# A change to a kernel

A Trainium2 kernel in raw Bass. Each change is traced through the code before it is run; then its result is given, and at the end why.

## The inputs

From the reference program:

~~~python
D_MODEL = 1024
BATCH = 1
SEQ = 128
DEPTH = 2
DEC_BATCH = 1
DEC_SEQ = 512
PAST_LEN = 256
GRID_W = 64
MLA_HEADS = D_MODEL // 128
MLA_NOPE = 64
MLA_ROPE = 32
MLA_V = 64
MLA_Q_RANK = 384
MLA_KV_RANK = 256
ROPE_BASE = 10000.0
Q_BLOCK = 128
HG_HEADS = D_MODEL // 256
HG_DK = 64
HG_DV = 64
HG_CHUNK = 16
HG_Z_CLIP = 60.0
MASK_NEG = -1e30
RW_HEADS = D_MODEL // 256
RW_HD = 64
RW_W_RANK = 64
RW_A_RANK = 64
RW_G_RANK = 128
RW_GN_EPS = 64e-5
N_EXPERTS = 16
EXPERT_FF = 1024
EC_FACTOR = 2
MLA_WIDTH = MLA_HEADS * MLA_V
HG_KW = HG_HEADS * HG_DK
HG_WIDTH = HG_HEADS * HG_DV
RW_WIDTH = RW_HEADS * RW_HD
MIX_WIDTH = MLA_WIDTH + HG_WIDTH + RW_WIDTH
MLA_COLS = MLA_Q_RANK + MLA_KV_RANK + MLA_ROPE
HG_COLS = 3 * HG_KW + 2 * HG_WIDTH
RW_COLS = 3 * RW_WIDTH + 2 * RW_W_RANK + 2 * RW_A_RANK + RW_G_RANK
IN_COLS = MLA_COLS + HG_COLS + RW_COLS
DEEPNORM_ALPHA = (2 * DEPTH) ** 0.25
DEEPNORM_BETA = (8 * DEPTH) ** -0.25
LN_EPS = 1e-5
RMS_EPS = 1e-6
~~~

The reference program's inputs, by name, type and shape:

~~~text
x_prompt: float32 [1, 128, 1024]
x_sample: float32 [1, 512, 1024]
cache_ckv: float32 [1, 2, 256, 256]
cache_krope: float32 [1, 2, 256, 32]
state_hgrn: float32 [1, 2, 2, 4, 64, 64]
state_rwkv: float32 [1, 2, 2, 4, 64, 64]
c: float32 [1, 1024]
c_ctx: float32 [1024]
ada_w: float32 [2, 1024, 6144]
ada_b: float32 [2, 6144]
w_in: float32 [2, 1024, 3104]
mla_q_norm: float32 [2, 384]
mla_w_uq: float32 [2, 384, 768]
mla_kv_norm: float32 [2, 256]
mla_w_ukv: float32 [2, 256, 1024]
hg_lb_logits: float32 [2, 2, 256]
hg_norm: float32 [2, 256]
rw_mu: float32 [2, 2, 1152]
rw_w0: float32 [2, 2, 256]
rw_w2: float32 [2, 2, 64, 256]
rw_a0: float32 [2, 2, 256]
rw_a2: float32 [2, 2, 64, 256]
rw_g2: float32 [2, 128, 256]
rw_k_k: float32 [2, 256]
rw_k_a: float32 [2, 256]
rw_r_k: float32 [2, 256]
rw_gn_w: float32 [2, 256]
rw_gn_b: float32 [2, 256]
w_out: float32 [2, 1024, 1024]
ln_g: float32 [2, 2, 1024]
ln_b: float32 [2, 2, 1024]
router: float32 [2, 1024, 16]
ex_w1: float32 [2, 16, 1024, 1024]
ex_w3: float32 [2, 16, 1024, 1024]
ex_w2: float32 [2, 16, 1024, 1024]
~~~

## The kernel

This version passes the check below. Parts that the changes do not touch are left out, as marked.

~~~python
from contextlib import ExitStack
import numpy as np
import concourse.bass as bass
from concourse import mybir
F32 = mybir.dt.float32
U32 = mybir.dt.uint32
ALU = mybir.AluOpType
ACT = mybir.ActivationFunctionType
AX = mybir.AxisListType.X
P = 128
DEPTH, DM, NPR, NSM = 2, 1024, 128, 512
NTOK = NPR + NSM
TILES = NTOK // P
KD = DM // P
# ... lines 15 to 20 left out
HH, HD = 4, 64
HG0 = MLA_COLS
RW0 = HG0 + 5 * HH * HD
NRW = 9
# ... lines 25 to 29 left out
C = 64
NCH = NTOK // C
# ... lines 32 to 36 left out
TOKC = MLA_COLS + HH * HD
HGT = 6
# ... lines 39 to 41 left out
def constants():
# ... lines 43 to 46 left out
    for j in range(LV):
# ... lines 48 to 50 left out
        m[1, j + 1] = m[0, j + 1].T
# ... lines 52 to 55 left out
    a, b = np.arange(C)[:, None], np.arange(C)[None, :]
    for d in range(2):
        strict, incl = ((a < b), (a <= b)) if d == 0 else ((a > b), (a >= b))
        for r in range(2):
            rwm[r * C:(r + 1) * C, d, :C] = strict
            rwm[r * C:(r + 1) * C, d, C:] = incl
    bds = m[:, 1:7].sum(1).transpose(2, 0, 1)
    blk = (s // C == t // C).astype(np.float32)
# ... lines 64 to 79 left out
    reset[:, 0, 0::C] = 0
    reset[:, 1, C - 1::C] = 0
    iota = np.broadcast_to(np.arange(NTOK, dtype=np.float32), (P, NTOK))
    base = np.broadcast_to(np.where(np.arange(CAP) < CAPS, NPR, 0).astype(np.float32), (NE, CAP))
    return {
        "ident": np.eye(P, dtype=np.float32), "hgm": hgm, "hgf": hgf, "rwm": rwm.reshape(P, -1), "bds": bds.reshape(P, -1),
        "blk": blk, "rope": rope.reshape(QK, -1), "rot": rot, "reset": reset.reshape(P, -1), "iota": iota,
        "base": base,
    }
PC = {}
_n = 0
for _name, _w in (("qn", 3), ("mu0", 9), ("mu1", 9), ("w0", 4), ("a0", 4), ("kk", 2), ("ka", 2), ("rk", 2),
                   ("hn", 2)):
    PC[_name] = _n
    _n += _w
NPC = _n
def layout(i):
# ... lines 97 to 99 left out
    tch = [HG0 + P * n for n in (0, 1)] + [HG0 + 2 * HH * HD + P * n for n in range(4)] + [RW0 + P * n for n in range(NRW)]
    tch += [HG0 + 4 * HH * HD + P * n for n in (0, 1)]
# ... lines 102 to 104 left out
    out = {
# ... lines 106 to 113 left out
        "lb": f("hg_lb_logits").reshape(DEPTH * 4, P).T,
# ... lines 115 to 118 left out
        "w_wa": np.stack([f("rw_w2"), f("rw_a2")], 1).reshape(DEPTH, 2, P, HH * HD).transpose(0, 2, 1, 3),
        "w_g2": f("rw_g2"),
        "s_hg": f("state_hgrn").reshape(DEPTH, 2, 2, P, HD),
        "s_rw": f("state_rwkv").reshape(DEPTH, 2, HH, HD, HD).transpose(0, 1, 2, 4, 3).reshape(DEPTH, 2, 2, P, HD),
# ... lines 123 to 128 left out
OUTS = [("y_p", (1, NPR, DM)), ("y_s", (1, NSM, DM)), ("n_ckv", (1, DEPTH, NPR, KVR)), ("n_kr", (1, DEPTH, NPR, ROPE)),
        ("n_hg", (1, DEPTH, 2, HH, HD, HD)), ("n_rw", (1, DEPTH, 2, HH, HD, HD))]
# ... lines 131 to 141 left out
    def link(self, ins):
        self.add(ins)
        self.join()
def program(nc, d, o, taps=(), depth=DEPTH, stop=99):
    ctx = ExitStack()
    used = []
    with ctx:
# ... lines 149 to 159 left out
        blk = sb("blk_sb", [P, P])
# ... lines 161 to 172 left out
        ps = ctx.enter_context(nc.psum_tensor("ps", [P, 8, 512], F32))
        mod_d = nc.dram_tensor("mod_d", (2, 6, KD, P), F32, kind="Internal").ap()
        h2_d = nc.dram_tensor("h2_d", (NTOK, DM), F32, kind="Internal").ap()
        def part(at, *shape, rows=P, dt=F32):
            n = int(np.prod(shape))
            v = arena[0:rows, at:at + n]
            if dt != F32:
                v = v.bitcast(dt)
            if len(shape) > 1:
                names = "abcdef"[:len(shape)]
                v = v.rearrange(f"p ({' '.join(names)}) -> p {' '.join(names)}", **dict(zip(names, shape)))
            return v, at + n
        hT, a0 = part(0, KD, NTOK)
        mixT = hT
        hgT, a1 = part(a0, HGT, NTOK)
# ... lines 188 to 197 left out
        S = {n: sem(n) for n in ("ld_const", "tap", "st_y")}
        S.update({n: ctx.enter_context(nc.semaphore(n)) for n in ("ld_x0", "ld_x1") + EXPERT_WEIGHT_SEMS})
        with nc.Block() as block:
# ... lines 201 to 204 left out
            def _(sp):
                for dst, src in ((ident, "ident"), (blk, "blk"), (rot, "rot")):
                    sp.dma_start(dst[:, :], d[src]).then_inc(S["ld_const"], 16)
# ... lines 208 to 225 left out
            def _(dve):
# ... lines 227 to 233 left out
                v.link(nc.vector.reciprocal(tmp[:, 3, :], tmp[:, 3, :]))
# ... lines 235 to 257 left out
        e.rwm, e.bds, e.blk, e.rope, e.rot, e.reset = rwm, bds, blk, rope, rot, reset
        e.scT, e.lball, e.lb, e.oml, e.modc, e.pcol = scT, lball, lb, oml, modc, pcol
        e.prow, e.eps, e.ps, e.mod_d, e.h2_d, e.part = prow, eps, ps, mod_d, h2_d, part
        e.hT, e.mixT, e.hgT, e.rwT, e.tok, e.gT, e.a0 = hT, mixT, hgT, rwT, tok, gT, a0
# ... lines 262 to 264 left out
        with nc.Fori(0, depth) as l:
# ... lines 266 to 271 left out
            for n, (f, names) in enumerate(PHASES):
# ... lines 273 to 280 left out
            if taps:
                with nc.Block() as block:
                    @block.sync
                    def _(sp):
                        for k, (name, f) in enumerate(taps):
# ... lines 286 to 300 left out
    nc, d, l, S = e.nc, e.d, e.l, e.S
# ... lines 302 to 307 left out
    ps = e.ps
# ... lines 309 to 357 left out
def phase_project(e):
    nc, d, l, S, ps = e.nc, e.d, e.l, e.S, e.ps
# ... lines 360 to 365 left out
    groups += [("T", c, g) for c in range(NT) for g in (1, 0)]
    groups += [("tok", t, s) for t in range(TILES) for s in range(3)]
    with nc.Block() as block:
# ... lines 369 to 378 left out
        def _(pe):
            for n, (kind, a, b) in enumerate(groups):
# ... lines 381 to 385 left out
                if kind == "x":
                    for k in range(4):
                        kk = 4 * b + k
                        i = nc.tensor.transpose(ps[:, n % 8, k * P:(k + 1) * P], e.x[:, a, kk * P:(kk + 1) * P], e.ident[:, :])
                elif kind == "T":
# ... lines 391 to 402 left out
        def place(n):
            kind, a, b = groups[n]
            if kind == "T":
                c0, c1 = (NPR, NTOK) if b else (0, NPR)
                if a < HGT:
                    dst = e.hgT[:, a, c0:c1]
                elif a < HGT + NRW:
                    dst = e.rwT[:, a - HGT, pad_at(c0):pad_at(c0) + c1 - c0]
                else:
                    dst = e.gT[:, a - HGT - NRW, c0:c1]
            else:
                c0, c1 = spans[b]
                dst = e.tok[:, a, c0:c1]
            return dst, ps[:, n % 8, 0:c1 - c0]
        @block.scalar
        def _(act):
            for n in range(0, len(groups), 2):
                act.wait_ge(S["pj_ps"], n + 1)
                kind, a, b = groups[n]
                if kind == "x":
                    g = 1 if a else 0
                    for k in range(4):
                        kk = 4 * b + k
                        i = nc.scalar.activation(e.hT[:, kk, a * P:(a + 1) * P], ps[:, n % 8, k * P:(k + 1) * P], ACT.Identity,
                                                 bias=e.modc[:, g, 0, kk:kk + 1], scale=e.modc[:, g, 1, kk:kk + 1])
                else:
                    dst, src = place(n)
                    i = nc.scalar.activation(dst, src, ACT.Copy)
                i.then_inc(S["pj_act"], 1)
        @block.vector
        def _(dve):
            v = e.chain("dve", dve)
            for col in (0, pad_at(NPR) - 1, PAD - 1):
                v.add(nc.vector.memset(e.rwT[:, :, col:col + 1], 0.0))
            for n in range(1, len(groups), 2):
                dve.wait_ge(S["pj_ps"], n + 1)
                kind, a, b = groups[n]
                if kind == "x":
                    g = 1 if a else 0
                    for k in range(4):
                        kk = 4 * b + k
                        i = nc.vector.tensor_scalar(e.hT[:, kk, a * P:(a + 1) * P], ps[:, n % 8, k * P:(k + 1) * P],
                                                    e.modc[:, g, 1, kk:kk + 1], e.modc[:, g, 0, kk:kk + 1], ALU.mult, ALU.add)
                else:
                    dst, src = place(n)
                    i = nc.vector.tensor_copy(dst, src)
# ... lines 449 to 455 left out
def phase_attention(e):
    nc, d, o, l, S, ps, tok = e.nc, e.d, e.o, e.l, e.S, e.ps, e.tok
# ... lines 458 to 483 left out
    with nc.Block() as block:
        @block.sync
        def _(sp):
            e.clear_last(sp)
            for dst, src in ((uq, d["w_uq"][l]), (uk, d["w_uk"][l]), (uv, d["w_uv"][l]),
                             (cache[:, :, 0:KVR], d["c_ckv"][l].rearrange("(t p) n -> p t n", p=P)),
                             (cache[:, :, KVR:], d["c_kr"][l].rearrange("(t p) n -> p t n", p=P))):
                sp.dma_start(dst, src).then_inc(S["ld_mla"], 16)
# ... lines 492 to 519 left out
        def _(pe):
# ... lines 521 to 582 left out
            for i, (h, t) in enumerate(units):
# ... lines 584 to 609 left out
        def _(act):
            a = e.chain("act", act)
            for t in range(TILES):
                a.add(nc.scalar.activation(pr[:, 0, 0:QR], tok[:, t, 0:QR], ACT.Square, accum_out=st[:, t:t + 1]))
                a.link(nc.scalar.activation(pr[:, 1, 0:KVR], tok[:, t, QR:QR + KVR], ACT.Square,
                                            accum_out=st[:, TILES + t:TILES + t + 1]))
            a.add(nc.scalar.activation(st[:, 0:TILES], st[:, 0:TILES], ACT.Sqrt, bias=e.eps[:, 0:1], scale=1.0 / QR))
            nc.scalar.activation(st[:, TILES:], st[:, TILES:], ACT.Sqrt, bias=e.eps[:, 0:1], scale=1.0 / KVR).then_inc(S["rms"], 1)
            for t in range(TILES):
                act.wait_ge(S["tq_ps"], t + 1)
                for k in range(3):
                    m = nc.scalar.activation(cqT[:, k, t * P:(t + 1) * P], ps[:, 2 * (t % 4), k * P:(k + 1) * P], ACT.Copy,
                                             scale=e.pcol[:, PC["qn"] + k:PC["qn"] + k + 1])
                m.then_inc(S["tq_ev"], 1)
            for t in range(KT):
                act.wait_ge(S["v_ps"], t + 1)
                nc.scalar.activation(V[:, t, :], ps[:, t % 4, :], ACT.Copy).then_inc(S["v_ev"], 1)
            def head_evacuate(h, g):
# ... lines 628 to 631 left out
                if kind[0] == "q":
                    c0, c1 = (NPR, NTOK) if kind == "q_grid" else (0, NPR)
                    m = nc.scalar.activation(QT[:, b, c0:c1], ps[0:QK, 7, 0:c1 - c0], ACT.Copy)
                else:
                    c0, c1 = (NPR + PAST, NKEY) if kind == "k_grid" else (0, NPR + PAST)
                    m = nc.scalar.activation(Kh[0:NOPE, b, c0:c1], ps[0:NOPE, 7, 0:c1 - c0], ACT.Copy)
                m.then_inc(S["qk_free"], 1)
            def exponent(i):
# ... lines 640 to 645 left out
                nc.scalar.activation(pr[:, i % 2, 0:c1 - c0], sc[:, 0:c1 - c0], ACT.Exp, bias=negm[:, i:i + 1], scale=SCALE,
# ... lines 647 to 650 left out
            for i, (h, t) in enumerate(units):
# ... lines 652 to 655 left out
            for t in range(TILES):
                act.wait_ge(S["mo_ps"], t + 1)
                nc.scalar.activation(e.mixT[:, 0:4, t * P:(t + 1) * P], ps[:, t % 4, :].rearrange("p (k n) -> p k n", k=4),
                                     ACT.Copy).then_inc(S["mo_ev"], 1)
            e.done("act", a)
        @block.gpsimd
        def _(pool):
# ... lines 663 to 666 left out
            mu = [e.pcol[:, PC[n]:PC[n] + NRW] for n in ("mu0", "mu1")]
# ... lines 668 to 680 left out
        def _(dve):
            v = e.chain("dve", dve)
            dve.wait_ge(S["rms"], 1)
            v.link(nc.vector.reciprocal(st[:, :], st[:, :]))
# ... lines 685 to 716 left out
            def output(i):
                h, t = units[i]
                dve.wait_ge(S["sc_exp"], i + 1)
                v.link(nc.vector.reciprocal(rinv[:, i:i + 1], rsum[:, i:i + 1]))
# ... lines 721 to 726 left out
            for i, (h, t) in enumerate(units):
# ... lines 728 to 745 left out
def phase_hgrn(e):
    nc, d, o, l, S, ps, tok = e.nc, e.d, e.o, e.l, e.S, e.ps, e.tok
# ... lines 748 to 779 left out
    def levels(eng, c, u):
        t, dr = units[u]
        cols = slice(t * P, (t + 1) * P)
# ... lines 783 to 816 left out
    def bank(g):
        w = 512 if g < 4 else 256
        return ps[:, g, 0:w], slice(512 * g, 512 * g + w)
    with nc.Block() as block:
# ... lines 821 to 835 left out
        def _(act):
            a = e.chain("act", act)
            for i, (c0, c1) in enumerate(parts):
                act.wait_ge(S["hg_z"], i + 1)
                a.add(nc.scalar.activation(kT[:, :, c0:c1], f[:, :, c0:c1], ACT.Sigmoid, scale=-1.0))
                a.join()
                nc.scalar.activation(f[:, :, c0:c1], f[:, :, c0:c1], ACT.Sigmoid).then_inc(S["hg_e"], 1)
                if i == 0:
                    act.wait_ge(S["hg_zero"], 1)
                for b in range(2):
                    r = slice(b * HD, (b + 1) * HD)
# ... lines 847 to 849 left out
            for u, (t, dr) in enumerate(units):
# ... lines 851 to 855 left out
                nc.scalar.activation(KRt[dr], ps[:, 7, 0:2 * P].rearrange("p (a b) -> p a b", a=2), ACT.Copy
# ... lines 857 to 859 left out
            nc.scalar.activation(sq, oT, ACT.Square).then_inc(S["hg_sq"], 1)
            for p in range(2):
                act.wait_ge(S["hg_ss"], p + 1)
                nc.scalar.activation(rs[:, p, :], ps[:, 2 * p:2 * p + 2, :].rearrange("p a b -> p (a b)")[:, 0:NTOK], ACT.Sqrt,
                                     bias=e.eps[:, 0:1], scale=1.0 / HD).then_inc(S["hg_rt"], 1)
            e.done("act", a)
        @block.gpsimd
        def _(pool):
# ... lines 868 to 873 left out
            for u, (t, dr) in enumerate(units):
# ... lines 875 to 888 left out
        def _(pe):
            def scores(u):
                t, dr = units[u]
                cols = slice(t * P, (t + 1) * P)
                def level(hp, j, dst):
                    nc_k = kT[:, 2 * dr + hp, cols] if j == 1 else KL[dr][:, j - 2, hp, :]
                    return nc.tensor.matmul(dst, nc_k, QL[dr][:, j - 1, hp].rearrange("p b n -> p (b n)"), start=True, stop=True)
# ... lines 896 to 912 left out
            def out(u):
# ... lines 914 to 922 left out
                for hp in range(2):
# ... lines 924 to 928 left out
                    for b in range(2):
                        r = slice(b * HD, (b + 1) * HD)
# ... lines 931 to 941 left out
            for u, (t, dr) in enumerate(units):
# ... lines 943 to 951 left out
                if (t, dr) not in last:
                    pe.wait_ge(S["kr_sb"], u + 1)
                    for hh in range(HH):
# ... lines 955 to 960 left out
            for p in range(2):
                nc.tensor.matmul(ps[:, 2 * p, :], e.blk[:, :], sq[:, 0:4, p, :], start=True, stop=True)
                nc.tensor.matmul(ps[:, 2 * p + 1, 0:P], e.blk[:, :], sq[:, 4, p, :], start=True, stop=True
                                 ).then_inc(S["hg_ss"], 1)
        @block.vector
        def _(dve):
# ... lines 967 to 1000 left out
            def state(u):
# ... lines 1002 to 1009 left out
                else:
                    dve.wait_ge(S["ld_hg"], 64)
                    for a in range(2):
                        for b in range(2):
                            r = slice(b * HD, (b + 1) * HD)
# ... lines 1015 to 1024 left out
            for u, (t, dr) in enumerate(units):
                for g in range(NG):
                    dve.wait_ge(S["at_ps"], NG * u + g + 1)
                    if g == 0 and u >= 2:
                        dve.wait_ge(S["oh_ps"], u - 1)
                    src, at = bank(g)
                    m0, m1, rep = ((0, 256, 2), (256, 512, 2))[g % 2] if g < 4 else (512, 576, 4)
                    nc.vector.tensor_tensor(am[:, u % 2, at].rearrange("p (b n) -> p b n", b=rep), src.rearrange("p (b n) -> p b n", b=rep),
                                            hgf[:, dr:dr + 1, m0:m1].to_broadcast([P, rep, m1 - m0]), ALU.mult
                                            ).then_inc(S["at_sb"], 1)
                if dr == 0 and u + 2 < U:
                    nxt = run_levels(u + 2)
                    for _ in range(14):
                        next(nxt)
                if u:
                    collect(u - 1)
                if (t, dr) not in last:
                    state(u)
                if dr == 1 and nxt:
                    for _ in nxt:
                        pass
                    nxt = None
            collect(U - 1)
            dve.wait_ge(S["ou_sb"], U)
            dve.sem_inc(S["hg_o"], 1)
            dve.wait_ge(S["hg_g"], 1)
            tiled = lambda a: a.rearrange("p (t n) -> p t n", t=TILES)
            for p in range(2):
                v.add(nc.vector.scalar_tensor_tensor(tiled(og[:, p, :]), tiled(e.gT[:, p, :]), e.pcol[:, PC["hn"] + p:PC["hn"] + p + 1],
                                                     oT[:, :, p, :], ALU.mult, ALU.mult))
            for p in range(2):
                dve.wait_ge(S["hg_rt"], p + 1)
                v.link(nc.vector.reciprocal(rs[:, p, :], rs[:, p, :]))
# ... lines 1058 to 1064 stand in the diff
    "ro_ev", "dxy_ps", "ls", "m_sb", "mt_ps", "mt_sb", "xy", "xy1",
)
def phase_rwkv(e):
    nc, d, o, l, S, ps = e.nc, e.d, e.o, e.l, e.S, e.ps
    R = slice(0, NTOK)
    HI, LO = slice(C, P), slice(0, C)
    kk, z = e.part(e.a0, 2, NTOK)
    T, z = e.part(z, 3, NTOK)
    assert z <= e.a1
    F = e.rwT[:, :, 0:NTOK]
    KB, z = e.part(e.a2, 4, NCH, 2, C)
    AR, z = e.part(z, 4, 2, NTOK)
    Vc, z = e.part(z, NCH, HH * HD, rows=C)
    VU, z = e.part(z, 2, 8, HD)
    KBt, z = e.part(z, 2, 4, P)
    RH, z = e.part(z, HH, HD)
    Sm, z = e.part(z, 4, 2, HD)
    Sn, z = e.part(z, 4, 2, HD)
    S0, z = e.part(z, 4, HD)
    S0b, z = e.part(z, 4, 2, HD)
    Sfin, z = e.part(z, 4, 2, HD)
    yst0 = z
    Yst, z = e.part(z, 2, TILES, HH, P)
    sq, _ = e.part(yst0, NCH * HH * HD, rows=C)
    Ms, z1 = e.part(e.a0, 2, HH, P)
    Mj, z1 = e.part(z1, 2, 2, HH, P)
    assert z1 <= e.a1
    M, z1 = e.part(e.a0, 2, 8, P)
    So, z1 = e.part(z1, 4, P)
    assert z1 <= e.a1
    X, z1 = e.part(e.a1, 2, HH, P)
    T1, z1 = e.part(z1, 2, HH, P)
    ys, z1 = e.part(e.a1, NCH, HH * HD, rows=C)
    assert z1 <= e.a1 + 4 * PAD
    mid, z = e.part(z, 4, NCH)
    end, z = e.part(z, 4, NCH)
    G, z = e.part(z, 4, NCH)
# ... lines 1102 to 1108 stand in the diff
    DECAY = -float(np.exp(-0.5))
    steps = [(0, 1), (1, 0)] + [(2 + i, NCH - 1 - i) for i in range(NCH - 2)]
    NS = len(steps)
    LVC = 5
    def blockrow(c):
        return slice(C * (c % 2), C * (c % 2) + C)
    first = (True, False) + (True,) * 4 + (False,) * 4
    pc = e.pcol
    def col(name, i):
        return pc[:, PC[name] + i:PC[name] + i + 1]
    def ck(c):
# ... lines 1120 to 1131 stand in the diff
            for dr in range(2):
                for par in range(2):
                    sp.dma_start(o["n_rw"][0, l, dr].rearrange("(a b) v k -> b v a k", a=2)[par],
                                 So[par * HD:(par + 1) * HD, 2 * dr:2 * dr + 2, par * HD:(par + 1) * HD]).then_inc(S["st_rw"], 16)
            sp.wait_ge(S["st_rw"], 64)
        @block.scalar
        def _(act):
            a = e.chain("act", act)
# ... lines 1140 to 1165 stand in the diff
            for t in range(TILES):
                for ln in range(2):
                    act.wait_ge(S["mt_ps"], 2 * t + ln + 1)
                    if t:
                        act.wait_ge(S["mj"], 2 * LVC * t)
                    nc.scalar.activation(Ms[:, ln], ps[:, 6 + ln, :].rearrange("p (a b) -> p a b", a=HH), ACT.Copy
                                         ).then_inc(S["mt_sb"], 1)
                for j in range(LVC):
                    for ln in range(2):
                        act.wait_ge(S["t1_ps"], (LVC * t + j) * 2 + ln + 1)
                        nc.scalar.activation(T1[:, ln], ps[:, 4 + ln, :].rearrange("p (a b) -> p a b", a=HH), ACT.Copy
                                             ).then_inc(S["t1_sb"], 1)
            for s in range(-1, NS):
                if s >= 0:
                    for dr in range(2):
                        act.wait_ge(S["u_ps"], 2 * s + dr + 1)
                        nc.scalar.activation(VU[HI, s % 2, 4 * dr:4 * dr + 4], ps[HI, 5 + dr, 0:4 * HD].rearrange("p (a b) -> p a b", a=4),
                                             ACT.Copy, scale=-1.0).then_inc(S["u_sb"], 1)
                if s + 1 < NS:
                    act.wait_ge(S["kb_ps"], s + 2)
                    nc.scalar.activation(KBt[:, (s + 1) % 2], ps[:, 4, :].rearrange("p (a b) -> p a b", a=4), ACT.Copy
                                         ).then_inc(S["kb_sb"], 1)
            act.wait_ge(S["fin_ps"], 1)
            nc.scalar.activation(So.rearrange("p a b -> p (a b)"), ps[:, 6, :], ACT.Copy).then_inc(S["rw_fin"], 1)
            act.wait_ge(S["gn_c"], 1)
            nc.scalar.activation(sq, ys.rearrange("p a b -> p (a b)"), ACT.Square).then_inc(S["gn_sq"], 1)
            act.wait_ge(S["gn_var"], 1)
            nc.scalar.activation(rs, rs, ACT.Sqrt, bias=e.eps[LO, 2:3], scale=1.0 / HD).then_inc(S["gn_rt"], 1)
            for k in range(2):
                act.wait_ge(S["ro_ps"], k + 1)
                nc.scalar.activation(e.mixT[:, 6 + k, :], ps[:, 2 * k:2 * k + 2, :].rearrange("p a b -> p (a b)")[:, 0:NTOK],
                                     ACT.Copy).then_inc(S["ro_ev"], 1)
            e.done("act", a)
        @block.gpsimd
        def _(pool):
            c = e.chain("pool", pool)
# ... lines 1202 to 1217 stand in the diff
                nc.gpsimd.tensor_scalar(F[:, 6 + p, R], F[:, 6 + p, R], col("rk", p), None, ALU.mult).then_inc(S["rw_bon"], 1)
            pool.wait_ge(S["rw_pre"], 4)
            def masked(dst, src, dr, j):
                return nc.gpsimd.tensor_tensor(dst, src, e.hgm[:, dr, (j + 1) * P:(j + 2) * P].rearrange("p (o n) -> p o n", o=1)
                                               .to_broadcast([P, HH, P]), ALU.mult)
            def next_mask(t, j, ln):
                k = LVC * t + j
                if k >= 2:
                    pool.wait_ge(S["t1_ps"], 2 * (k - 2) + ln + 1)
                masked(Mj[:, ln, k % 2], Ms[:, ln], ln, j + 1).then_inc(S["mj"], 1)
            idn = e.ident[:, :].rearrange("p (o n) -> p o n", o=1).to_broadcast([P, HH, P])
            for t in range(TILES):
                for ln in range(2):
                    pool.wait_ge(S["mt_sb"], 2 * t + ln + 1)
                    c.add(masked(X[:, ln], T1[:, ln], 1 - ln, 0))
                    c.link(masked(Yst[:, ln, t], Ms[:, ln], ln, 0))
                    c.add(nc.gpsimd.tensor_tensor(X[:, ln], idn, X[:, ln], ALU.subtract))
                    c.link(nc.gpsimd.tensor_tensor(Yst[:, ln, t], idn, Yst[:, ln, t], ALU.subtract))
                    pool.sem_inc(S["xy1"], 1)
                    next_mask(t, 0, ln)
                for j in range(1, LVC):
                    for ln in range(2):
                        next_mask(t, j, ln)
            pool.wait_ge(S["vt_ev"], NCH // 2)
            for s, chunks in enumerate(steps):
                if s >= 2:
                    pool.wait_ge(S["y_ps"], s - 1)
                for dr in range(2):
                    c.add(nc.gpsimd.tensor_copy(VU[LO, s % 2, 4 * dr:4 * dr + 4, :],
                                                Vc[:, chunks[dr], :].rearrange("p (a v) -> p a v", a=4)))
                c.join()
                nc.gpsimd.memset(VU[HI, s % 2], 0.0).then_inc(S["vz"], 1)
# ... lines 1250 to 1263 stand in the diff
                if n >= 2:
                    pe.wait_ge(S["vt_ev"], n - 1)
                for i in range(2):
                    for p in range(2):
# ... lines 1268 to 1278 stand in the diff
                    if t:
                        pe.wait_ge(S["xy"], 2 * (LVC * t - 1) + ln + 1)
                    for par in range(2):
                        for pair in range(2):
                            r, dp = slice(HD * par, HD * par + HD), 2 * ln + pair
                            m = nc.tensor.matmul(ps[:, 2 * ln + par, pair * P:(pair + 1) * P], AR[r, dp, 0, t * P:(t + 1) * P],
                                                 KB[r, dp, 2 * t:2 * t + 2, 1, :], start=True, stop=True)
                        m.then_inc(S["l_ps"], 1)
                for ln in range(2):
                    pe.wait_ge(S["ls"], 2 * t + ln + 1)
                    for h in range(HH):
                        m = nc.tensor.transpose(ps[:, 6 + ln, h * P:(h + 1) * P], T1[:, ln, h, :], e.ident[:, :])
                    m.then_inc(S["mt_ps"], 1)
                for j in range(LVC):
                    for ln in range(2):
                        n = (LVC * t + j) * 2 + ln
                        if j == 0:
                            pe.wait_ge(S["xy1"], 2 * t + ln + 1)
                        else:
                            pe.wait_ge(S["xy"], n - 1)
                        pe.wait_ge(S["mj"], n + 1)
                        for h in range(HH):
                            m = nc.tensor.matmul(ps[:, 4 + ln, h * P:(h + 1) * P], Mj[:, ln, (LVC * t + j) % 2, h, :], X[:, ln, h, :],
                                                 start=True, stop=True)
                        m.then_inc(S["t1_ps"], 1)
                    for ln in range(2):
                        pe.wait_ge(S["t1_sb"], (LVC * t + j) * 2 + ln + 1)
                        if j < LVC - 1:
                            for h in range(HH):
                                nc.tensor.matmul(ps[:, 2 * ln, h * P:(h + 1) * P], Yst[:, ln, t, h, :], T1[:, ln, h, :],
                                                 start=True, stop=True)
                        for h in range(HH):
                            m = nc.tensor.matmul(ps[:, 2 * ln + 1, h * P:(h + 1) * P], T1[:, ln, h, :], Yst[:, ln, t, h, :],
                                                 start=True, stop=True)
# ... lines 1313 to 1315 left out
            def matrices(s):
# ... lines 1317 to 1320 left out
                for par in range(2):
                    for dp in range(4):
                        r, c = slice(HD * par, HD * par + HD), chunks[dp // 2]
                        m = nc.tensor.matmul(ps[:, par, dp * P:(dp + 1) * P], KB[r, dp, c].rearrange("p a b -> p (a b)"),
                                             AR[r, dp, :, ck(c)], start=True, stop=True)
                    m.then_inc(S["m_ps"], 1)
                for dp in range(4):
                    m = nc.tensor.transpose(ps[:, 4, dp * P:(dp + 1) * P], KB[:, dp, chunks[dp // 2]].rearrange("p a b -> p (a b)"),
                                            e.ident[:, :])
                m.then_inc(S["kb_ps"], 1)
            def with_state(dst, dp, c, w, s):
                nc.tensor.matmul(dst, AR[:, dp, w, ck(c)], Sm[:, dp].rearrange("p a b -> p (a b)"), start=True, stop=False,
                                 skip_group_check=True)
                for par in range(2):
                    u = 2 * dp + par
                    m = nc.tensor.matmul(dst[:, par * HD:(par + 1) * HD], M[:, s % 2, u, w * C:(w + 1) * C], VU[:, s % 2, u, :],
# ... lines 1337 to 1339 left out
            for s, chunks in enumerate(steps):
# ... lines 1341 to 1350 left out
                for dr in range(2):
                    c = chunks[dr]
                    for h in range(HH):
# ... lines 1354 to 1356 left out
                if s + 1 < NS:
                    matrices(s + 1)
                pe.wait_ge(S["u_sb"], 2 * s + 2)
                pe.wait_ge(S["kb_sb"], s + 1)
                for dp in range(4):
                    m = nc.tensor.matmul(ps[:, 7, dp * P:(dp + 1) * P], KBt[:, s % 2, dp, :],
                                         VU[:, s % 2, 2 * dp:2 * dp + 2, :].rearrange("p a b -> p (a b)"), start=True, stop=True)
                m.then_inc(S["rs_ps"], 1)
                for dp in range(4):
                    m = with_state(ps[LO, 5, dp * P:(dp + 1) * P], dp, chunks[dp // 2], 1, s)
                m.then_inc(S["y_ps"], 1)
            pe.wait_ge(S["rw_sfin"], 1)
            for dp in range(4):
                m = nc.tensor.transpose(ps[:, 6, dp * P:(dp + 1) * P], Sfin[:, dp].rearrange("p a b -> p (a b)"), e.ident[:, :])
            m.then_inc(S["fin_ps"], 1)
            pe.wait_ge(S["rw_bon"], 2)
            pe.wait_ge(S["y_ev"], NS)
            for c in range(NCH):
                for p in range(2):
                    m = nc.tensor.matmul(ps[LO, 7, c * HH + 2 * p:c * HH + 2 * p + 2], F[:, 6 + p, ck(c)], e.blk[:, 0:P:C],
                                         start=True, stop=True)
            m.then_inc(S["bo_ps"], 1)
            for c in range(NCH):
                m = nc.tensor.matmul(ps[LO, c // 2, (c % 2) * 256:(c % 2 + 1) * 256], F[:, 8, ck(c)], g2, start=True, stop=True)
            m.then_inc(S["ga_ps"], 1)
            pe.wait_ge(S["rw_out"], 1)
            for k in range(2):
                for c in range(NCH):
                    m = nc.tensor.transpose(ps[:, 2 * k + c // 8, (c % 8) * C:(c % 8 + 1) * C], ys[:, c, k * P:(k + 1) * P],
                                            e.ident[LO, LO])
                m.then_inc(S["ro_ps"], 1)
        @block.vector
        def _(dve):
# ... lines 1390 to 1412 stand in the diff
                a, b, c = e.reset[:, dr, R], lw, T[:, 0, R]
                if dr:
                    a, b, c = a[:, ::-1], b[:, ::-1], c[:, ::-1]
                v.link(nc.vector.tensor_tensor_scan(c, a, b, 0.0, ALU.mult, ALU.add))
                m0, e0 = (C // 2 - 1, C - 1) if dr == 0 else (C // 2, 0)
                g = by_chunk(T[:, 0, R])
                per = lambda a: a[:, dp, :].rearrange("p (c o) -> p c o", o=1)
                v.add(nc.vector.tensor_copy(per(mid), g[:, :, m0:m0 + 1]))
                v.link(nc.vector.tensor_copy(per(end), g[:, :, e0:e0 + 1]))
                v.link(nc.vector.tensor_tensor(g, g, per(mid).to_broadcast([P, NCH, C]), ALU.subtract))
# ... lines 1423 to 1428 stand in the diff
                dve.wait_ge(S["rw_ex"], 3 * dp + 2)
                v.add(nc.vector.tensor_tensor(AR[:, dp, 1, R], AR[:, dp, 1, R], F[:, p, R], ALU.mult))
                dve.wait_ge(S["rw_ex"], 3 * dp + 3)
                m = nc.vector.tensor_tensor(lw, lw, kk[:, p, R], ALU.mult)
                v.link(m)
                dve.sem_inc(S["rw_pre"], 1)
            v.link(nc.vector.tensor_tensor(G, end, mid, ALU.subtract))
            for dst, src, rows in ((slice(0, 1), slice(1, 2), (0, 2)), (slice(2, NCH - 1), slice(3, NCH), (0, 2)),
                                   (slice(1, 2), slice(0, 1), (2, 4)), (slice(3, NCH), slice(2, NCH - 1), (2, 4))):
                q = slice(*rows)
                v.link(nc.vector.tensor_tensor(G[:, q, dst], G[:, q, dst], mid[:, q, src], ALU.add))
            dve.sem_inc(S["rw_G0"], 1)
            v.add(nc.vector.memset(Sm, 0.0))
# ... lines 1442 to 1448 stand in the diff
                    v.add(nc.vector.tensor_tensor(S0b[r, 2 * dr:2 * dr + 2, par, :], S0[r, 2 * dr:2 * dr + 2, :],
                                                  mid[r, 2 * dr:2 * dr + 2, c:c + 1].to_broadcast([C, 2, HD]), ALU.mult))
            v.join()
            dve.sem_inc(S["sm"], 1)
            dve.wait_ge(S["rw_bon"], 2)
            for t in range(TILES):
                for ln in range(2):
                    strict = e.bds[:, ln:ln + 1, :].to_broadcast([P, 2, P])
                    for par in range(2):
                        dve.wait_ge(S["l_ps"], 4 * t + 2 * ln + par + 1)
                        dst = T1[:, ln].rearrange("p (a b) c -> p a b c", a=2)[:, :, par, :]
                        v.add(nc.vector.tensor_tensor(dst, ps[:, 2 * ln + par, 0:2 * P].rearrange("p (a b) -> p a b", a=2), strict,
                                                      ALU.mult))
                    v.join()
                    dve.sem_inc(S["ls"], 1)
                for j in range(LVC):
                    for ln in range(2):
                        dve.wait_ge(S["dxy_ps"], (LVC * t + j) * 2 + ln + 1)
                        if j < LVC - 1:
                            v.add(nc.vector.tensor_tensor(X[:, ln], X[:, ln], ps[:, 2 * ln, :].rearrange("p (a b) -> p a b", a=HH),
                                                          ALU.subtract))
                        v.link(nc.vector.tensor_tensor(Yst[:, ln, t], Yst[:, ln, t],
                                                       ps[:, 2 * ln + 1, :].rearrange("p (a b) -> p a b", a=HH), ALU.subtract))
                        dve.sem_inc(S["xy"], 1)
            def mask(s):
                for par in range(2):
                    dve.wait_ge(S["m_ps"], 2 * s + par + 1)
                    Mv = M[:, s % 2].rearrange("p (d a b) c -> p d a b c", d=2, a=2)
                    for dr in range(2):
                        nc.vector.tensor_tensor(Mv[:, dr, :, par, :], ps[:, par, dr * 2 * P:(dr + 1) * 2 * P].rearrange("p (a c) -> p a c", a=2),
                                                e.rwm[:, dr:dr + 1, :].to_broadcast([P, 2, P]), ALU.mult).then_inc(S["m_sb"], 1)
            mask(0)
            for s, chunks in enumerate(steps):
# ... lines 1482 to 1489 left out
                for dr in range(2):
                    q = slice(2 * dr, 2 * dr + 2)
# ... lines 1492 to 1498 left out
                for dr in range(2):
                    dst = ys[:, chunks[dr], :]
                    src = ps[LO, 5, dr * 4 * HD:(dr + 1) * 4 * HD]
                    if first[s]:
                        v.add(nc.vector.tensor_copy(dst, src))
                    else:
                        v.add(nc.vector.tensor_tensor(dst, dst, src, ALU.add))
# ... lines 1506 to 1508 left out
            col3 = lambda a: a.rearrange("p (n o) -> p n o", o=1).to_broadcast([C, NCH * HH, HD])
            row3 = lambda i: e.prow[LO, i:i + 1, :].to_broadcast([C, NCH, HH * HD])
# ... lines 1511 to 1518 left out
            v.link(nc.vector.reciprocal(rs, rs))
# ... lines 1520 to 1523 left out
            v.link(nc.vector.tensor_copy(mu, ps[LO, 7, 0:NCH * HH]))
            Vv = Vc.rearrange("p c (h v) -> p (c h) v", v=HD)
            v.link(nc.vector.tensor_tensor(Vv, Vv, col3(mu), ALU.mult))
            v.link(nc.vector.tensor_tensor(ys, ys, Vc, ALU.add))
            dve.wait_ge(S["ga_ps"], 1)
            v.link(nc.vector.tensor_tensor(ys.rearrange("p c v -> p (c v)"), ys.rearrange("p c v -> p (c v)"),
                                           ps[LO, 0:5, :].rearrange("p a b -> p (a b)"), ALU.mult))
            dve.sem_inc(S["rw_out"], 1)
            e.done("dve", v)
def norm_steps(e, pre, src, brow, gb, y, st, src_ready, src_sem):
    nc, S, x = e.nc, e.S, e.x
    def vector(dve, v):
        dve.wait_ge(S[pre + "ld"], 32)
        for t in range(TILES):
# ... lines 1538 to 1555 left out
            v.link(nc.vector.reciprocal(st[:, t, 14:15], st[:, t, 14:15]))
            v.link(nc.vector.tensor_scalar(st[:, t, 15:16], st[:, t, 12:13], st[:, t, 14:15], -1.0, ALU.mult, ALU.mult))
            dve.sem_inc(S[pre + "nm"], 1)
    def scalar(act):
        for t in range(TILES):
            act.wait_ge(S[pre + "var"], t + 1)
            nc.scalar.activation(st[:, t, 14:15], st[:, t, 13:14], ACT.Sqrt, bias=e.eps[:, 1:2]).then_inc(S[pre + "sd"], 1)
            act.wait_ge(S[pre + "nm"], t + 1)
            nc.scalar.activation(x[:, t, :], y[:, t % 2, :], ACT.Identity, bias=st[:, t, 15:16], scale=st[:, t, 14:15]
# ... lines 1565 to 1584 left out
def phase_output(e):
    nc, d, l, S, ps = e.nc, e.d, e.l, e.S, e.ps
    z = e.a0
# ... lines 1588 to 1665 left out
def load_w13(e, sp, x, j, mem):
    for a, name in enumerate(("ex_w1", "ex_w3")):
# ... lines 1668 to 1675 left out
def phase_route(e):
    nc, d, l, S, ps = e.nc, e.d, e.l, e.S, e.ps
# ... lines 1678 to 1690 left out
    with nc.Block() as block:
# ... lines 1692 to 1699 left out
        def _(pe):
            for n in range(NG):
# ... lines 1702 to 1704 left out
                for k in range(4):
                    kk = 4 * b + k
                    m = nc.tensor.transpose(ps[:, n % 8, k * P:(k + 1) * P], e.x[:, t, kk * P:(kk + 1) * P], e.ident[:, :])
# ... lines 1708 to 1724 left out
        def _(act):
            for n in range(0, NG, 2):
# ... lines 1727 to 1729 left out
                for k in range(4):
                    kk = 4 * b + k
                    m = nc.scalar.activation(hT[:, kk, t * P:(t + 1) * P], ps[:, n % 8, k * P:(k + 1) * P], ACT.Identity,
                                             bias=e.modc[:, g, 3, kk:kk + 1], scale=e.modc[:, g, 4, kk:kk + 1])
# ... lines 1734 to 1737 left out
        def _(dve):
            v = e.chain("dve", dve)
            for n in range(1, NG, 2):
# ... lines 1741 to 1743 left out
                for k in range(4):
                    kk = 4 * b + k
                    m = nc.vector.tensor_scalar(hT[:, kk, t * P:(t + 1) * P], ps[:, n % 8, k * P:(k + 1) * P],
                                                e.modc[:, g, 4, kk:kk + 1], e.modc[:, g, 3, kk:kk + 1], ALU.mult, ALU.add)
# ... lines 1748 to 1756 left out
            v.link(nc.vector.reciprocal(mx, mx))
# ... lines 1758 to 1786 left out
def phase_experts(e):
    nc, d, l, S, ps = e.nc, e.d, e.l, e.S, e.ps
# ... lines 1789 to 1795 left out
    with nc.Block() as block:
# ... lines 1797 to 1825 left out
        def _(pe):
# ... lines 1827 to 1833 left out
            def scatter(i):
                pe.wait_ge(S["ye_sb"], i * 2 + 2)
                pe.wait_ge(S["g_sb"], i + 1)
                for k, (t, h) in enumerate(blocks):
# ... lines 1838 to 1881 left out
        def _(act):
            with act.Fori(0, NI) as i:
                for b in range(2):
# ... lines 1885 to 1894 left out
                    nc.scalar.activation(yC[b * 32:b * 32 + CAPP, :], yes[c0:c0 + CAPP, :], ACT.Copy).then_inc(S["yc_sb"], 1)
                    nc.scalar.activation(yP[p0:p0 + CAPS, :], yes[p0:p0 + CAPS, :], ACT.Copy).then_inc(S["ye_sb"], 1)
        @block.vector
        def _(dve):
# ... lines 1899 to 1921 left out
            def add(i):
                for k, (t, h) in enumerate(blocks):
# ... lines 1924 to 1950 left out
    nc, S = e.nc, e.S
# ... lines 1952 to 1996 left out
~~~

## The check

Each version is built for the chip and then run in the instruction-level simulator with its race detector on. The run must end, and the outputs must be finite and agree with the reference within bounds. A version can fail by a data race, a semaphore race, a deadlock, NaN or inf, wrong values, a read of memory that it has not written, or a refusal by the build. The simulator fills memory that was never written with NaN and refuses most reads of bytes that still belong to an earlier tile. The race detector takes semaphore waits and drains, with what follows from them, as order. Queue order serves between TensorE's matmuls and transposes, except in the row-tile case below; on another engine it does not order a compute instruction's write after an earlier compute instruction's read, whatever the distance. It also counts as data races, when nothing orders them, two engines on one PSUM bank and 32-partition quadrant, reads included; two matmuls from different row tiles of one tiling mode into one bank and quadrant; and two Pool instructions in which different Q7 cores both read or both write the same 16 partitions, the cores being counted from each operand's start partition. A wait on an engine's compute instruction covers its earlier compute instructions. Most reads of SBUF or PSUM bytes last written under another tensor's name are refused, padding included.

## Change 1, to the kernel above

~~~diff
--- before.py
+++ after.py
@@ -1058,7 +1058,7 @@
                 nc.vector.tensor_tensor(e.mixT[:, 4 + p, :], og[:, p, :], rs[:, p, :], ALU.mult).then_inc(S["hg_on"], 1)
             e.done("dve", v)
 RWKV_SEMS = (
-    "ld_rw", "rw_th", "rw_k0", "rw_ksq", "lo_ps", "lo_ev", "vt_ps", "vt_ev", "kn_ps",
+    "ld_rw", "rw_wz", "rw_oka", "rw_th", "rw_k0", "rw_ksq", "lo_ps", "lo_ev", "vt_ps", "vt_ev", "kn_ps",
     "rw_kmax", "rw_krt", "rw_kn", "rw_kd", "rw_bon", "rw_E", "rw_ex", "rw_pre", "rw_G0", "rw_G", "m_ps", "l_ps",
     "kb_ps", "kb_sb", "mj", "t1_ps", "t1_sb", "sm", "vz", "rh_ps", "rh_sb", "u_ps", "u_sb", "rs_ps", "y_ps", "y_ev",
     "rw_sfin", "fin_ps", "rw_fin", "st_rw", "gn_c", "gn_sq", "gn_var", "gn_rt", "bo_ps", "ga_ps", "rw_out", "ro_ps",
@@ -1102,7 +1102,8 @@
     Gb, z = e.part(z, 4, NCH, 2)
     mu, z = e.part(z, NCH * HH, rows=C)
     rs, z = e.part(z, NCH * HH, rows=C)
-    wwa, z = e.part(z, 2, HH * HD)
+    wwa, z = e.part(z, 2, 2, HH * HD)
+    oka, z = e.part(z, 2)
     g2, z = e.part(z, HH * HD)
     assert z <= ARENA, z
     cut = ((NPR, NTOK), (0, NPR))
@@ -1120,12 +1121,16 @@
         return slice(C * c, C * c + C)
     def by_chunk(a):
         return a.rearrange("p (c t) -> p c t", t=C)
-    lora = [(w, dr, pair, i) for w in range(2) for dr in range(2) for pair in range(2) for i in range(2)]
+    lora = [(w, dr, pair, i) for dr in range(2) for pair in range(2) for w in (1, 0) for i in range(2)]
+    ksq = lambda p: AR[:, 2 + p, 1, R]
     with nc.Block() as block:
         @block.sync
         def _(sp):
             e.clear_last(sp)
-            sp.dma_start(wwa, d["w_wa"][l]).then_inc(S["ld_rw"], 16)
+            sp.wait_ge(S["rw_wz"], 1)
+            for dr in range(2):
+                r = slice(C * dr, C * dr + C)
+                sp.dma_start(wwa[r, dr], d["w_wa"][l, r]).then_inc(S["ld_rw"], 16)
             sp.dma_start(g2, d["w_g2"][l]).then_inc(S["ld_rw"], 16)
             sp.dma_start(S0, d["s_rw"][l].rearrange("d a p v -> p (d a) v")).then_inc(S["ld_rw"], 16)
             sp.wait_ge(S["rw_fin"], 1)
@@ -1140,26 +1145,27 @@
             nc.scalar.activation(F[:, 6, R], F[:, 6, R], ACT.Tanh).then_inc(S["rw_th"], 1)
             for p in range(2):
                 act.wait_ge(S["rw_k0"], p + 1)
-                nc.scalar.activation(T[:, p, R], kk[:, p, R], ACT.Square).then_inc(S["rw_ksq"], 1)
+                nc.scalar.activation(ksq(p), kk[:, p, R], ACT.Square).then_inc(S["rw_ksq"], 1)
             for n, (w, dr, pair, i) in enumerate(lora):
+                if n == 4:
+                    for p in range(2):
+                        act.wait_ge(S["rw_kmax"], p + 1)
+                        nc.scalar.activation(ksq(p), ksq(p), ACT.Sqrt).then_inc(S["rw_krt"], 1)
                 act.wait_ge(S["lo_ps"], n + 1)
                 c0, c1 = cut[i]
                 dst = by_chunk(AR[:, 2 * dr + pair, 0, c0:c1]) if w == 0 else KB[:, 2 * dr + pair, c0 // C:c1 // C, 1, :]
-                nc.scalar.activation(dst, by_chunk(ps[:, n % 4 * 2 + dr, 0:c1 - c0]), ACT.Sigmoid, bias=col("a0" if w else "w0", 2 * dr + pair)
+                nc.scalar.activation(dst, by_chunk(ps[:, n % 8, 0:c1 - c0]), ACT.Sigmoid, bias=col("a0" if w else "w0", 2 * dr + pair)
                                      ).then_inc(S["lo_ev"], 1)
             a.add(nc.scalar.activation(F[:, 8, R], F[:, 8, R], ACT.Sigmoid))
-            for n in range(NCH // 2):
-                act.wait_ge(S["vt_ps"], n + 1)
-                nc.scalar.activation(Vc[:, 2 * n:2 * n + 2, :], ps[LO, 2 * (n % 2), :].rearrange("p (a b) -> p a b", a=2), ACT.Copy
-                                     ).then_inc(S["vt_ev"], 1)
-            for p in range(2):
-                act.wait_ge(S["rw_kmax"], p + 1)
-                nc.scalar.activation(T[:, p, R], T[:, p, R], ACT.Sqrt).then_inc(S["rw_krt"], 1)
             for dp in range(4):
                 act.wait_ge(S["rw_E"], dp + 1)
                 nc.scalar.activation(T[:, 2, R], T[:, 0, R], ACT.Exp, scale=-1.0).then_inc(S["rw_ex"], 1)
                 nc.scalar.activation(AR[:, dp, 1, R], T[:, 0, R], ACT.Exp).then_inc(S["rw_ex"], 1)
                 nc.scalar.activation(AR[:, dp, 0, R], AR[:, dp, 0, R], ACT.Exp).then_inc(S["rw_ex"], 1)
+            for n in range(NCH // 2):
+                act.wait_ge(S["vt_ps"], n + 1)
+                nc.scalar.activation(Vc[:, 2 * n:2 * n + 2, :], ps[LO, 2 * (n % 2), :].rearrange("p (a b) -> p a b", a=2), ACT.Copy
+                                     ).then_inc(S["vt_ev"], 1)
             act.wait_ge(S["rw_G0"], 1)
             a.link(nc.scalar.activation(G, G, ACT.Exp))
             nc.scalar.activation(mid, mid, ACT.Exp).then_inc(S["rw_G"], 1)
@@ -1202,16 +1208,17 @@
             for dp in range(4):
                 dr, p = divmod(dp, 2)
                 if dp == 0:
+                    pool.wait_ge(S["rw_oka"], 1)
+                pool.wait_ge(S["lo_ev"], 4 * dp + 2)
+                c.link(nc.gpsimd.tensor_scalar(by_chunk(T[:, 1, R]), KB[:, dp, :, 1, :], col("ka", p), oka[:, p:p + 1], ALU.mult, ALU.add))
+                c.link(nc.gpsimd.tensor_tensor(KB[:, dp, :, 0, :], by_chunk(T[:, 1, R]), by_chunk(F[:, 2 + p, R]), ALU.mult))
+                if dp == 0:
                     pool.wait_ge(S["lo_ev"], len(lora))
-                    pool.wait_ge(S["rw_kn"], 2)
-                c.link(nc.gpsimd.tensor_scalar(by_chunk(T[:, 1, R]), KB[:, dp, :, 1, :], -1.0, col("ka", p), ALU.add, ALU.mult))
-                c.link(nc.gpsimd.tensor_scalar(T[:, 1, R], T[:, 1, R], 1.0, None, ALU.add))
-                c.link(nc.gpsimd.tensor_tensor(KB[:, dp, :, 0, :], by_chunk(T[:, 1, R]), by_chunk(F[:, 2 + p, R]), ALU.mult))
                 if dr == 0:
-                    c.link(nc.gpsimd.tensor_copy(by_chunk(F[:, 6 + p, R]), KB[:, dp, :, 0, :]))
+                    m = nc.gpsimd.tensor_copy(by_chunk(F[:, 6 + p, R]), KB[:, dp, :, 0, :])
                 else:
-                    c.link(nc.gpsimd.tensor_tensor(by_chunk(F[:, 6 + p, R]), by_chunk(F[:, 6 + p, R]), KB[:, dp, :, 0, :], ALU.add))
-                nc.gpsimd.tensor_tensor(KB[:, dp, :, 1, :], KB[:, dp, :, 1, :], by_chunk(kk[:, p, R]), ALU.mult).then_inc(S["rw_kd"], 1)
+                    m = nc.gpsimd.tensor_tensor(by_chunk(F[:, 6 + p, R]), by_chunk(F[:, 6 + p, R]), KB[:, dp, :, 0, :], ALU.add)
+                m.then_inc(S["rw_kd"], 1)
                 pool.wait_ge(S["rw_kd"], dp + 1)
             for p in range(2):
                 c.link(nc.gpsimd.tensor_tensor(F[:, 6 + p, R], F[:, 6 + p, R], F[:, p, R], ALU.mult))
@@ -1250,14 +1257,20 @@
             e.done("pool", c)
         @block.tensor
         def _(pe):
-            pe.wait_ge(S["ld_rw"], 48)
             pe.wait_ge(S["rw_th"], 1)
+            for p in range(2):
+                pe.wait_ge(S["rw_ksq"], p + 1)
+                for i, (c0, c1) in enumerate(cut):
+                    nc.tensor.matmul(ps[:, 4 + 2 * p + i, 0:c1 - c0], e.blk[:, :], ksq(p)[:, c0:c1], start=True, stop=True
+                                     ).then_inc(S["kn_ps"], 1)
+            pe.wait_ge(S["ld_rw"], 64)
             for n, (w, dr, pair, i) in enumerate(lora):
-                if n >= 4:
-                    pe.wait_ge(S["lo_ev"], n - 3)
+                if n == 4:
+                    pe.wait_ge(S["rw_kmax"], 2)
+                if n >= 8:
+                    pe.wait_ge(S["lo_ev"], n - 7)
                 c0, c1 = cut[i]
-                r = slice(C * dr, C * dr + C)
-                nc.tensor.matmul(ps[:, n % 4 * 2 + dr, 0:c1 - c0], wwa[r, w, pair * P:(pair + 1) * P], F[r, 6 + w, c0:c1],
+                nc.tensor.matmul(ps[:, n % 8, 0:c1 - c0], wwa[:, dr, w, pair * P:(pair + 1) * P], F[:, 6 + w, c0:c1],
                                  start=True, stop=True).then_inc(S["lo_ps"], 1)
             pe.wait_ge(S["lo_ev"], len(lora))
             for n in range(NCH // 2):
@@ -1268,11 +1281,6 @@
                         m = nc.tensor.transpose(ps[LO, 2 * (n % 2), i * 256 + p * P:i * 256 + (p + 1) * P], F[:, 4 + p, ck(2 * n + i)],
                                                 e.ident[:, :])
                 m.then_inc(S["vt_ps"], 1)
-            for p in range(2):
-                pe.wait_ge(S["rw_ksq"], p + 1)
-                for i, (c0, c1) in enumerate(cut):
-                    m = nc.tensor.matmul(ps[:, 4 + 2 * p + i, 0:c1 - c0], e.blk[:, :], T[:, p, c0:c1], start=True, stop=True)
-                    m.then_inc(S["kn_ps"], 1)
             pe.wait_ge(S["rw_pre"], 4)
             for t in range(TILES):
                 for ln in range(2):
@@ -1390,23 +1398,25 @@
             v = e.chain("dve", dve)
             for p in range(2):
                 nc.vector.tensor_scalar(kk[:, p, R], F[:, 2 + p, R], col("kk", p), None, ALU.mult).then_inc(S["rw_k0"], 1)
+            nc.vector.memset(wwa, 0.0).then_inc(S["rw_wz"], 1)
+            nc.vector.tensor_scalar(oka, pc[:, PC["ka"]:PC["ka"] + 2], -1.0, 1.0, ALU.mult, ALU.add).then_inc(S["rw_oka"], 1)
             for p in range(2):
                 dve.wait_ge(S["kn_ps"], 2 * p + 2)
                 for i, (c0, c1) in enumerate(cut):
-                    m = nc.vector.tensor_scalar(T[:, p, c0:c1], ps[:, 4 + 2 * p + i, 0:c1 - c0], 1e-12, None, ALU.max)
+                    m = nc.vector.tensor_scalar(ksq(p)[:, c0:c1], ps[:, 4 + 2 * p + i, 0:c1 - c0], 1e-12, None, ALU.max)
                     if i == 0:
                         v.link(m)
                 m.then_inc(S["rw_kmax"], 1)
             for p in range(2):
                 dve.wait_ge(S["rw_krt"], p + 1)
-                v.link(nc.vector.reciprocal(T[:, p, R], T[:, p, R]))
+                v.link(nc.vector.reciprocal(ksq(p), ksq(p)))
                 dve.wait_ge(S["rw_k0"], p + 1)
-                nc.vector.tensor_tensor(kk[:, p, R], kk[:, p, R], T[:, p, R], ALU.mult).then_inc(S["rw_kn"], 1)
+                nc.vector.tensor_tensor(kk[:, p, R], kk[:, p, R], ksq(p), ALU.mult).then_inc(S["rw_kn"], 1)
             dve.wait_ge(S["rw_kn"], 2)
-            dve.wait_ge(S["lo_ev"], len(lora))
             for dp in range(4):
                 dr, p = divmod(dp, 2)
                 lw = AR[:, dp, 0, R]
+                dve.wait_ge(S["lo_ev"], 4 * dp + 4)
                 v.link(nc.vector.tensor_scalar(lw, lw, DECAY, None, ALU.mult))
                 if dp:
                     dve.wait_ge(S["rw_ex"], 3 * dp)
@@ -1423,6 +1433,7 @@
                 nc.vector.tensor_tensor(lw, T[:, 0, R], lw, ALU.subtract).then_inc(S["rw_E"], 1)
                 dve.wait_ge(S["rw_E"], dp + 1)
                 dve.wait_ge(S["rw_kd"], dp + 1)
+                v.link(nc.vector.tensor_tensor(KB[:, dp, :, 1, :], KB[:, dp, :, 1, :], by_chunk(kk[:, p, R]), ALU.mult))
                 dve.wait_ge(S["rw_ex"], 3 * dp + 1)
                 for w in range(2):
                     v.add(nc.vector.tensor_tensor(KB[:, dp, :, w, :], KB[:, dp, :, w, :], by_chunk(T[:, 2, R]), ALU.mult))
@@ -1442,7 +1453,7 @@
             v.add(nc.vector.memset(S0b, 0.0))
             v.link(nc.vector.memset(Gb, 0.0))
             dve.wait_ge(S["rw_G"], 1)
-            dve.wait_ge(S["ld_rw"], 48)
+            dve.wait_ge(S["ld_rw"], 64)
             for par, r in enumerate((LO, HI)):
                 v.add(nc.vector.tensor_copy(Gb[r, :, :, par:par + 1], G[r].rearrange("p a (c o) -> p a c o", o=1)))
                 for dr, c in ((0, 2), (1, NCH - 1)):
~~~

### Trace

1. Hunks in order.
 - RWKV_SEMS: adds "rw_wz" and "rw_oka".
 - Parts: `wwa` grows from 2x256 to 2x2x256 floats; new `oka` [P,2]; `g2` shifts.
 - `lora` is reordered to dr, pair, w in (1,0), i; `ksq(p)` = AR[:,2+p,1,R]. SP waits rw_wz, then issues two half DMAs into wwa; ld_rw totals 64.
 - ScalarE: Square and Sqrt act on ksq, Sqrt at n==4; lora banks become n%8; the Vc evacuation (banks 0 and 2) moves behind the twelve Exps.
 - Pool: reads oka, waits lo_ev per dp, increments rw_kd on the F[:,6+p] write; the KB[..1] times kk product leaves.
 - PE: kn matmuls (banks 4 to 7) move first; lora matmuls use K=128 and n%8; the kn block after the transposes goes.
 - DVE: memset wwa, make oka, ksq normalisation, per-dp lo_ev wait, KB[..1] times kk product, ld_rw 64.

2. Weights. Does every wwa byte have a writer before PE reads? `nc.vector.memset(wwa, 0.0).then_inc(S["rw_wz"], 1)` fills all 128 partitions. `sp.wait_ge(S["rw_wz"], 1)` precedes the DMAs, which write rows 0–63 at dr=0 and 64–127 at dr=1, each [64,2,256], matching `d["w_wa"][l, r]`. Four DMAs (two wwa, g2, S0) add 64, and `pe.wait_ge(S["ld_rw"], 64)` needs all of them. The full count means landed data by the Trainium skill's page on DMA. The zero half contributes 0 for finite F, so the K=128 product equals the former K=64 one. Closed.

3. Lora order. n = 8dr+4pair+(0 or 2)+i = 4dp+(0,1) for w=1 and 4dp+(2,3) for w=0. At dp=0 Pool's `lo_ev >= 4 * dp + 2` covers n=0,1, the KB writes; DVE's `4 * dp + 4` covers n=2,3, the AR writes. At dp=3 these are 14 and 16. Only ScalarE increments lo_ev. Closed.

4. Banks in the lora part. kn writes banks 4,5 for p=0 and 6,7 for p=1. DVE reads them after kn_ps 2 and 4, then raises rw_kmax. Lora n=0..3 use banks 0..3, and n=4 follows `pe.wait_ge(S["rw_kmax"], 2)`. For n=8 the wait is lo_ev 1, the evacuation of bank 0; for n=15 it is lo_ev 8, bank 7. Closed by `n - 7`.

5. ksq. Square writes it, PE reads it after rw_ksq, DVE overwrites after kn_ps 2p+2, Sqrt follows rw_kmax p+1, the reciprocal follows rw_krt and is linked, and the product with kk raises rw_kn. The next later writers of AR[:,2,1] and AR[:,3,1] are the Exps at dp=2,3, behind rw_E 3 and 4, which DVE raises only after `dve.wait_ge(S["rw_kn"], 2)`. No clash.

6. oka. It equals 1-ka, so KB*ka+oka = 1+(a-1)*ka, the old formula. Two fp32 [P,1] scalars share a dtype. Pool waits rw_oka first. T[:,1] is now only Pool's scratch. F[:,6+p] is overwritten only after lo_ev 16, which follows every lora matmul that read F[:,6] and F[:,7]. Then DVE's new KB[..1] product follows `rw_kd >= dp + 1`, and Pool's read of KB[..1] was linked before that increment. Sound.

7. Could the moved ScalarE block hang? ScalarE reaches the Exps after 16 lora evacuations. rw_E comes from DVE, which needs lo_ev, rw_kn, rw_kd and rw_ex; Pool's rw_kd needs only lo_ev and rw_oka. None needs vt_ps or vt_ev. PE meanwhile issues transposes n=0,1, stalls at n=2 for vt_ev 1, and ScalarE supplies it after the Exps. No cycle.

8. What did the old position of the Vc evacuation order? PE's transposes n=0..4 write `ps[LO, 2 * (n % 2), ...]`: banks 0,2,0,2,0. `if n >= 2: pe.wait_ge(S["vt_ev"], n - 1)` gives vt_ev 1, 2 and 3 for n=2,3,4. After the loop PE therefore knows evacuations 0, 1 and 2 are done, but not 3 (bank 2) nor 4 (bank 0).
 The next PE lines are `pe.wait_ge(S["rw_pre"], 4)` and then, at t=0 where `if t:` skips its wait, matmuls into `ps[:, 2 * ln + par, ...]`: bank 0 for ln=0, par=0, and bank 2 for ln=1, par=0, over all 128 partitions.
 Does rw_pre 4 imply vt_ev 5? Its last DVE increment follows `dve.wait_ge(S["rw_ex"], 3 * dp + 3)` with dp=3, that is rw_ex 12. Before the change, ScalarE ran the five Vc copies ahead of the Exps, so rw_ex 12 covered them. After it, the copies follow the Exps in ScalarE's program, so rw_ex 12 covers none of them.
 
9. Is there another edge? DVE's other waits up to rw_pre are on kn_ps, krt, k0, kn, lo_ev, rw_ex, rw_E and rw_kd; none reaches the Vc copies. Pool's `pool.wait_ge(S["vt_ev"], NCH // 2)` stands after its mask loop and gates no early PE instruction. The printed PE lines from the last vt_ps to the first L matmul hold only the rw_pre wait.
 A concrete schedule: PE issues transpose n=4 into bank 0 once vt_ev is 3. ScalarE still has copies n=3 (bank 2) and n=4 (bank 0) to perform. rw_pre is typically already 4 or soon will be, so PE overwrites bank 0 while or before `Vc[:, 8:10, :]` is read from `ps[LO, 0, :]`. That is a write against an unordered read at the same bytes. For ln=1 the write to bank 2 likewise has no edge after copy n=3. The Trainium skill's PSUM page says TensorE writing and ScalarE reading one bank and quadrant at once is a collision.

10. Remaining places. X, T1 and Ms overlay F and kk, but X and T1 are first written by DVE and Pool after rw_bon 2 or later; Vc reads PSUM, and F[:,4:6] lies past the X and T1 bytes. The DVE ld_rw wait of 64 matches the four loads. ARENA is not printed, and the growth is 514 floats (2,056 bytes), so no total can be formed.

11. Weighing. Steps 2 to 7 leave nothing open. Steps 8 and 9 show two pairs, the L matmuls into banks 0 and 2 at t=0 against ScalarE's Vc copies n=4 and n=3, that no semaphore orders; the vt_ev waits stop at 3 of 5. No order exists on any schedule, so a detector that works from semaphore edges should report it, ahead of any numeric damage to V. The forecast is a data race on PSUM.

Verdict before the run: it fails with a data race (chance of passing: 4 in 100).

### Result

The version failed with a data race.

~~~text
PsumBankConflict: PSUM bank conflict (core 0): Activation READ(ps) and the earlier PE WRITE(ps) both use PSUM bank 2, partitions 0-31, and nothing orders them: the earlier instruction is PE instruction #1754 and engine Activation is only synchronized with PE instructions through #1744.
Prior Instruction I-5537 :  PE Matmult out=[dt.float32@ps_set+1152:[[4096, 128], [1, 128]]] in=[dt.float32@arena_set+18651:[[40600, 64], [128, 2], [1, 64]], dt.float32@arena_set+23707:[[40600, 64], [1, 128]]] start_tensor_calc=True stop_tensor_calc=True tile_size=(64, 128) tile_position=(0, 0)  update:S[l_ps]++1
Current Instruction I-5003 : ACT Activation wait:S[vt_ps]>=4 out=[dt.float32@arena_set+26523:[[40600, 64], [1, 512]]] in=[dt.float32@ps_set+1024:[[4096, 64], [1, 512]], 0, 1, 0] func=ActivationFunctionType.Copy  update:S[vt_ev]++1
~~~

## Trying a fix

Steps 8 and 9 found this fault. In bank 2, PE I-5537 is the t=0 L matmul for ln=1, par=0, pair=1, updating `l_ps`; Activation I-5003, waiting for `vt_ps` 4, is Vc copy n=3. PE needs `vt_ev` 5, which also covers copy n=4 in bank 0.

~~~diff
--- before.py
+++ after.py
@@ -1282,4 +1282,5 @@
                                                 e.ident[:, :])
                 m.then_inc(S["vt_ps"], 1)
+            pe.wait_ge(S["vt_ev"], NCH // 2)
             pe.wait_ge(S["rw_pre"], 4)
             for t in range(TILES):
~~~

NCH is 10, so `vt_ev` ends at 5 and the wait covers both unordered copies before any L matmul. All five transposes are issued ahead of it, and ScalarE's copies need only `vt_ps` after the Exps, so no cycle forms. Later users of banks 0 and 2 follow from `l_ps`. The chief remaining risk is a second fault hidden in the reordered normalisation or in left-out lines; the printed waits there look complete. Chance of passing: 90 in 100.

The patched version passed the check.

The run confirms that one wait removes the reported conflict and that no second fault hid behind it; it says nothing of a chip, where the patched version was not run. The patch cures the fault. The first L matmul writes bank 0, which copy n=4 reads last, so the wait on all five copies adds no more order than that matmul needs. It gives up only the unsafe overlap of the L matmuls with the copies, and keeps the change whole.

## Why change 1 failed

The check decides the case: two engines on one PSUM bank and 32-partition quadrant need an order from waits or drains between them, reads included. Before the change ScalarE made the Vc copies ahead of the Exps, so rw_ex 12, on which the fourth rw_pre rests, covered all five. A chip could be harmed too: the Trainium skill's PSUM page says a TensorE write and a ScalarE read there at the same time raise PSUM_COLLISION, and the read mostly gets wrong data; the matmul could also destroy the V values before they are copied.

The trace in hindsight. The forecast was right. Step 8 decided it: it counted vt_ev 3 of 5 on the PE side and saw that rw_ex 12 no longer covers the copies. Step 9 named both pairs, and the message reports the one in bank 2. The patched version passes with one added wait, which supports steps 2 to 7 (weights, lora order, ksq, oka, hang) as far as the simulator goes. Step 10 left the space total open because ARENA was not printed; the build got past it.

To carry over. When a block of PSUM evacuations moves later in its engine's program, find which increments used to follow it and which waits relied on them, then check for each bank whether the next access by another engine is still ordered, by its own wait or through a chain, after the last evacuation of that bank.
